# A change to a kernel

A Trainium2 kernel in Tile. Each change is traced through the code before it is run; then its result is given, and at the end why.

## The inputs

From the reference program:

~~~python
D_MODEL = 2048
BATCH = 1
SEQ = 512
DEPTH = 1
N_DN_HEADS = 6
DN_HEAD_DIM = 128
DN_WIDTH = N_DN_HEADS * DN_HEAD_DIM
DN_QKV_WIDTH = 3 * DN_WIDTH
DN_CONV = 4
DN_CHUNK = 64
DT_MIN = 0.001
DT_MAX = 0.1
N_SWA_HEADS = 6
N_SWA_KV = 2
SWA_HEAD_DIM = 128
SWA_WIDTH = N_SWA_HEADS * SWA_HEAD_DIM
SWA_KV_WIDTH = N_SWA_KV * SWA_HEAD_DIM
WINDOW = 128
SWA_BLOCK = 128
MEM_LEN = 256
N_MEM_HEADS = 4
MEM_HEAD_DIM = 128
MEM_WIDTH = N_MEM_HEADS * MEM_HEAD_DIM
N_BUCKETS = 32
MAX_DISTANCE = 128
N_BRANCHES = 3
D_FF = 4 * D_MODEL
EPS = 1e-6
IN_SIZES = [DN_QKV_WIDTH, DN_WIDTH, N_DN_HEADS, N_DN_HEADS,
            SWA_WIDTH, SWA_KV_WIDTH, SWA_KV_WIDTH, MEM_WIDTH, N_BRANCHES * D_MODEL]
IN_WIDTH = sum(IN_SIZES)
IN_SPLITS = [int(v) for v in np.cumsum(IN_SIZES[:-1])]
kernel_name = "hybrid_gdn_swa_memxattn_layer"
_first_inputs = setup_inputs
~~~

The reference program's inputs, by name, type and shape:

~~~text
x: float32 [1, 512, 2048]
mem: float32 [1, 256, 2048]
attn_norm_w: float32 [1, 2048]
w_in: float32 [1, 2048, 11020]
dn_conv_w: float32 [1, 4, 2304]
dn_A_log: float32 [1, 6]
dn_dt_bias: float32 [1, 6]
dn_out_norm_w: float32 [1, 128]
swa_q_norm_w: float32 [1, 128]
swa_k_norm_w: float32 [1, 128]
swa_sinks: float32 [1, 6]
rel_bias: float32 [32, 6]
mem_norm_w: float32 [1, 2048]
w_mem_kv: float32 [1, 2048, 1024]
xq_norm_w: float32 [1, 128]
xk_norm_w: float32 [1, 128]
p_dn: float32 [1, 768, 2048]
p_swa: float32 [1, 768, 2048]
p_mem: float32 [1, 512, 2048]
w_out: float32 [1, 2048, 2048]
mlp_norm_w: float32 [1, 2048]
w_mlp_up: float32 [1, 2048, 8192]
w_mlp_down: float32 [1, 8192, 2048]
~~~

## The kernel

This version passes the check below. Parts that the changes do not touch are left out, as marked.

~~~python
from contextlib import ExitStack
import concourse.bass as bass
import concourse.tile as tile
from concourse import mybir
from concourse._compat import with_exitstack
F32 = mybir.dt.float32
F32R = mybir.dt.float32r
BF16 = mybir.dt.bfloat16
AF = mybir.ActivationFunctionType
ALU = mybir.AluOpType
AX = mybir.AxisListType
P = 128
D = 2048
S = 512
NT = S // P
KT = D // P
NH = 6
HD = 128
DFF = 8192
EPS = 1e-6
NEG = -1.0e30
COL_DN = 0
COL_BA = 3072
COL_SQ = 3084
COL_SK = 3852
COL_SV = 4108
COL_MQ = 4364
COL_G = 4876
SCALE = HD ** -0.5
N_SLOTS = 75
YA, YB, YC, YX, YM = 10, 9, 5, 4, 14
RAWS = 4
SEVEN = (
# ... lines 34 to 42 left out
def tile_layer(ctx: ExitStack, tc: tile.TileContext, a, out: bass.AP):
    nc = tc.nc
    const = ctx.enter_context(tc.tile_pool(name="const", bufs=1))
    st = ctx.enter_context(tc.tile_pool(name="st", bufs=1))
    big = ctx.enter_context(tc.tile_pool(name="big", bufs=1))
    wp = ctx.enter_context(tc.tile_pool(name="wp", bufs=1))
    dram = ctx.enter_context(tc.tile_pool(name="dram", bufs=1, space=bass.MemoryType.DRAM))
    pacc = ctx.enter_context(tc.tile_pool(name="pacc", bufs=4, space=bass.MemoryType.PSUM))
    psm = ctx.enter_context(tc.tile_pool(name="psm", bufs=4, space=bass.MemoryType.PSUM))
    def T(name, dt=F32, shape=(P, 512)):
        return big.tile(list(shape), dt, tag="T", bufs=N_SLOTS, name=name)
    def acc_tile(name):
        return pacc.tile([P, 512], F32, tag="acc", name=name)
    def sm(name, shape=(P, 512)):
        return psm.tile(list(shape), F32, tag="sm", name=name)
    def small(name, n, tag=None, bufs=2):
        return st.tile([P, n], F32, tag=tag or name, bufs=bufs, name=name)
    def junk(n):
        return st.tile([P, n], BF16, tag="jk", bufs=2, padded_shape=[P, 512], name="jk")
    ident = const.tile([P, P], F32, name="ident")
    nc.scalar.dma_start(out=ident, in_=a["c_mat"][:, 0:P])
    vm = T("vm", shape=(P, P))
    nc.gpsimd.memset(vm, 0.0)
    nc.scalar.dma_start(out=vm[0:16], in_=a["mem_norm_w"].rearrange("o (r c) -> (o r) c", c=P))
    mem_p = [[T("xm") for _ in range(4)] for _ in range(2)]
    def mem_load(c):
        for t in range(2):
            nc.sync.dma_start(out=mem_p[t][c], in_=a["mem"][0, t * P:(t + 1) * P, c * 512:(c + 1) * 512])
# ... lines 71 to 73 left out
    vmem = const.tile([P, 16], F32, name="vmem")
    nc.vector.tensor_copy(out=vmem, in_=vps[:, 0:16])
    mhalf = const.tile([P, 16], F32, name="mhalf")
    nc.gpsimd.memset(mhalf, -0.5)
    def rsqrt(out_ap, in_ap, n):
        nc.gpsimd.tensor_tensor(out=out_ap, in0=in_ap, in1=mhalf[:, :n], op=ALU.pow)
    def wload(src, n):
        raw = wp.tile([P, 2, n], F32, tag="raw", bufs=RAWS, padded_shape=[P, 2, 512], name="raw")
        if len(src.shape) == 3:
            nc.sync.dma_start(out=raw, in_=src)
        else:
            for k in range(2):
                nc.sync.dma_start(out=raw[:, k, :].rearrange("p (a b) -> p a b", b=src.shape[3]), in_=src[:, k])
        return wsplit(raw, n)
    def wsplit(raw, n):
        hi = wp.tile([P, 2, n], F32R, tag="whi", bufs=3, padded_shape=[P, 2, 512], name="whi")
        nc.scalar.copy(out=hi, in_=raw)
        lo = wp.tile([P, 2, n], F32R, tag="wlo", bufs=3, padded_shape=[P, 2, 512], name="wlo")
        nc.vector.tensor_tensor(out=lo, in0=raw, in1=hi.bitcast(F32), op=ALU.subtract)
        return hi, lo
    def rows(w, k0, c0, n):
        return w[k0:k0 + 2 * P, c0:c0 + n].rearrange("(k p) c -> p k c", p=P)
    last_mm = [None]
    def mm3(ps, l_hi, l_lo, r_hi, r_lo, first, last):
        nc.tensor.matmul(ps, lhsT=l_hi, rhs=r_hi, start=first, stop=False)
        nc.tensor.matmul(ps, lhsT=l_hi, rhs=r_lo, start=False, stop=False)
        last_mm[0] = nc.tensor.matmul(ps, lhsT=l_lo, rhs=r_hi, start=False, stop=last)
    def feat_major(srcs, act, nacc):
        accs = [acc_tile("fa") for _ in range(nacc)]
        ng_ = len(srcs)
        for g, s in enumerate(srcs):
            hi, lo = wload(s, nacc * P)
            for j in range(nacc):
                for k in range(2):
                    ah, al = act[2 * g + k]
                    c = slice(j * P, (j + 1) * P)
                    mm3(accs[j], hi[:, k, c], lo[:, k, c], ah, al, g == 0 and k == 0, g == ng_ - 1 and k == 1)
                pump()
        return accs
    def tok_major(srcs, act, n, ntok):
        accs = [acc_tile("ta") for _ in range(ntok)]
        ng_ = len(srcs)
        for g, s in enumerate(srcs):
            hi, lo = wload(s, n)
            for t in range(ntok):
                for k in range(2):
                    ah, al = act[2 * g + k]
                    c = slice(t * P, (t + 1) * P)
                    mm3(accs[t][:, :n], ah[:, c], al[:, c], hi[:, k, :], lo[:, k, :], g == 0 and k == 0, g == ng_ - 1 and k == 1)
                pump()
        return accs
    def split_evac(ps, w_ap, hi, lo):
        nc.scalar.activation(out=hi, in_=ps, func=AF.Copy, scale=w_ap)
        nc.vector.scalar_tensor_tensor(out=lo, in0=ps, scalar=w_ap, in1=hi.bitcast(F32), op0=ALU.mult, op1=ALU.subtract)
    w_in = a["w_in"][0]
    bg = []
    def pump(width=3):
        for gen in bg[:width]:
            with tc.issue_after(last_mm[0].ins):
                if next(gen, "end") == "end":
                    bg.remove(gen)
    def start(gen):
        bg.append(gen)
        return gen
    def finish(*gens):
        while any(g in bg for g in gens):
            pump()
    hm = []
    def mem_transposed(kp):
        hh = T("hm_h", F32R, (P, 2, 256))
        hl = T("hm_l", F32R, (P, 2, 256))
        ps = sm("tr", (P, 2, 256))
        for k in range(2):
            kt = 2 * kp + k
            for t in range(2):
                nc.tensor.transpose(ps[:, k, t * P:(t + 1) * P], mem_p[t][kt // 4][:, (kt % 4) * P:(kt % 4 + 1) * P], ident)
        for k in range(2):
            kt = 2 * kp + k
            split_evac(ps[:, k, :], vmem[:, kt:kt + 1], hh[:, k, :], hl[:, k, :])
            hm.append((hh[:, k, :], hl[:, k, :]))
    w_kv = a["w_mem_kv"][0]
    def kv_chunk(c0, on_group):
        accs = [acc_tile("kv") for _ in range(2)]
        for g in range(8):
            on_group(g)
            hi, lo = wload(rows(w_kv, 256 * g, c0, 512), 512)
            for t in range(2):
                for k in range(2):
                    ah, al = hm[2 * g + k]
                    c = slice(t * P, (t + 1) * P)
                    mm3(accs[t], ah[:, c], al[:, c], hi[:, k, :], lo[:, k, :], g == 0 and k == 0, g == 7 and k == 1)
                pump()
        return accs
    x_p = [[T("xx") for _ in range(4)] for _ in range(4)]
    def first(g):
        if g in (0, 2, 4):
            mem_load(g // 2 + 1)
        if g == 3:
            late_constants()
        if g >= 4:
            for c in range(4):
                nc.sync.dma_start(out=x_p[g - 4][c], in_=a["x"][0, (g - 4) * P:(g - 3) * P, c * 512:(c + 1) * 512])
        mem_transposed(g)
    vcol = const.tile([P, P], F32, name="vcol")
    wk_swa = const.tile([P, 1], F32, name="wk_swa")
    wk_mem = const.tile([P, 1], F32, name="wk_mem")
    def late_constants():
        vrow = T("vrow", shape=(P, P))
        nc.gpsimd.memset(vrow, 0.0)
        nc.scalar.dma_start(out=vrow[0:16], in_=a["attn_norm_w"].rearrange("o (r c) -> (o r) c", c=P))
        nc.scalar.dma_start(out=vrow[32:48], in_=a["mlp_norm_w"].rearrange("o (r c) -> (o r) c", c=P))
# ... lines 185 to 193 left out
    cm = const.tile([P, 5, P], F32, name="cm")
    nc.scalar.dma_start(out=cm, in_=a["c_mat"][:, P:].rearrange("p (a b) -> p a b", a=5))
    anti, tri, strict, sel0, sel1 = [cm[:, i, :] for i in range(5)]
    cc = const.tile([P, 5, 64], F32, name="cc")
    nc.scalar.dma_start(out=cc, in_=a["c_blk"].rearrange("p (a b) -> p a b", a=5))
    tri_c, strict_c, lev4, lev5, low16 = [cc[:, i, :] for i in range(5)]
    cw = const.tile([P, 4], F32, name="cw")
    nc.scalar.dma_start(out=cw, in_=a["c_sel"])
    tri_r = const.tile([P, P], F32R, name="tri_r")
    strict_r = const.tile([P, P], F32R, name="strict_r")
    nc.vector.tensor_copy(out=tri_r, in_=tri)
    nc.vector.tensor_copy(out=strict_r, in_=strict)
    brow = const.tile([P, 3, NH], F32, name="brow")
    for i, n in enumerate(("dn_A_log", "dn_dt_bias", "swa_sinks")):
        nc.scalar.dma_start(out=brow[:, i, :], in_=a[n][0].partition_broadcast(P))
    eye16 = const.tile([32, 256], F32, name="eye16")
    nc.scalar.dma_start(out=eye16, in_=a["c_eye"])
    ones = const.tile([P, 2], F32, name="ones")
    nc.gpsimd.memset(ones, 1.0)
    hT = []
    def x_norm():
        pieces = []
        for t in range(4):
            row = []
            ss = small("ss_x", 4)
            for c in range(4):
                xt = x_p[t][c]
                nc.scalar.activation(out=junk(512), in_=xt, func=AF.Square, accum_out=ss[:, c:c + 1])
                row.append(xt)
                if c % 2:
                    yield
# ... lines 225 to 229 left out
            for c in range(4):
                nc.vector.tensor_scalar(out=row[c], in0=row[c], scalar1=ri, scalar2=None, op0=ALU.mult)
            pieces.append(row)
            yield
        for _ in range(YX):
            yield
        for kt in range(KT):
# ... lines 237 to 241 left out
            split_evac(ps.rearrange("p t c -> p (t c)"), vcol[:, kt:kt + 1], hh, hl)
            hT.append((hh, hl))
            if kt % 2:
                yield
    kmT = [T("kmT", shape=(P, 2, 256)) for _ in range(2)]
    rmem = const.tile([P, 2], F32, name="rmem")
    def mem_post():
# ... lines 249 to 259 left out
        for t in range(2):
# ... lines 261 to 268 left out
            nc.vector.tensor_tensor(out=m4, in0=m4, in1=rk.unsqueeze(2).broadcast_to([P, 4, P]), op=ALU.mult)
            mkn.append(m4)
            yield
        for _ in range(4):
# ... lines 273 to 281 left out
    for t in range(2):
        m = T("mk_sb")
        nc.scalar.copy(out=m, in_=mk[t])
        mk_sb.append(m)
    xn = start(x_norm())
    mp_ = start(mem_post())
    mvp = kv_chunk(512, lambda g: pump(1))
    mv = []
    for t in range(2):
        m = T("mv")
        nc.scalar.activation(out=m, in_=mvp[t], func=AF.Copy, scale=rmem[:, t:t + 1])
        mv.append(m)
    finish(xn)
    toep = []
    def rel_tiles():
        oh = T("oh", shape=(P, 384))
        nc.scalar.dma_start(out=oh, in_=a["c_hot"])
        ng = T("ng", shape=(P, 384))
        nc.scalar.dma_start(out=ng, in_=a["c_neg"])
        rel = T("rel", shape=(P, P))
        nc.gpsimd.memset(rel, 0.0)
        nc.scalar.dma_start(out=rel[:32, :NH], in_=a["rel_bias"])
        yield
        bps = sm("bps", (P, 384))
        nc.tensor.matmul(bps, lhsT=rel, rhs=oh, start=True, stop=True)
        ev = T("ev", shape=(P, 384))
        nc.vector.tensor_tensor(out=ev, in0=bps, in1=ng, op=ALU.add)
        scr = dram.tile([NH, 384], F32, name="scr")
# ... lines 310 to 312 left out
        for hp in range(NH // 2):
            rv = T("rv", shape=(P, 2, 256))
            for j in range(2):
                base = scr[2 * hp + j, :]
                nc.scalar.dma_start(out=rv[:, j, :], in_=bass.AP(tensor=base.tensor, offset=base.offset, ap=[[1, P], [1, 256]]))
            rvs.append(rv)
        yield
        for hp in range(NH // 2):
            tps = sm("tps", (P, 2, 256))
            for j in range(2):
                nc.tensor.matmul(tps[:, j, :], lhsT=anti, rhs=rvs[hp][:, j, :], start=True, stop=True)
            tt = T("toep", shape=(P, 2, 256))
            nc.vector.tensor_copy(out=tt, in_=tps)
            toep.extend([tt[:, 0, :], tt[:, 1, :]])
# ... lines 327 to 329 left out
    for g in range(8):
        raw = wp.tile([P, 2, 268], F32, tag="raw", bufs=RAWS, padded_shape=[P, 2, 512], name="raw")
# ... lines 332 to 334 left out
        for t in range(4):
            for k in range(2):
                ah, al = hT[2 * g + k]
                c = slice(t * P, (t + 1) * P)
                mm3(accs[t][:, :268], ah[:, c], al[:, c], hi[:, k, :], lo[:, k, :], g == 0 and k == 0, g == 7 and k == 1)
        pump()
    bak = []
    for t in range(4):
        b_ = T("bak_sb", shape=(P, 268))
        nc.scalar.copy(out=b_, in_=accs[t][:, :268])
        bak.append(b_)
    beta = const.tile([P, 4, NH], F32, name="beta")
    gg = const.tile([P, 4, NH], F32, name="gg")
    eg = const.tile([P, 4, 4, NH], F32, name="eg")
    gr_ = const.tile([P, 4, NH], F32R, name="gr")
    gr = gr_.bitcast(F32)
    gl = const.tile([P, 4, NH], F32, name="gl")
    expG, expL, gc = eg[:, 0], eg[:, 1], (eg[:, 2], eg[:, 3])
    kT = [T("kT") for _ in range(2)]
    def th_(name):
        return small(name, 24, bufs=1).rearrange("p (t h) -> p t h", t=4)
    def decay():
        bb, xa, na = th_("bb"), th_("xa"), th_("na")
# ... lines 358 to 388 left out
        for i, m in enumerate((tri, strict, sel0, sel1)):
            nc.tensor.matmul(gps[:, i, :], lhsT=m, rhs=gflat, start=True, stop=True)
        nc.scalar.activation(out=eg, in_=gps.rearrange("p i (t h) -> p i t h", h=NH), func=AF.Exp)
        yield
    def win_keys():
        kns = []
        for t in range(4):
# ... lines 396 to 402 left out
            nc.vector.tensor_tensor(out=kn, in0=kn, in1=rk.unsqueeze(2).broadcast_to([P, 2, P]), op=ALU.mult)
            kns.append(kn)
            yield
        yield
# ... lines 407 to 417 left out
    for t in range(4):
        if t % 2 == 0:
            v = T("vS", shape=(P, 2, 256))
        nc.scalar.copy(out=v[:, t % 2, :], in_=v4[t][:, :256])
        vS.append(v[:, t % 2, :])
    oT = {}
    def bc(x):
        return x.unsqueeze(2).broadcast_to([P, 4, P])
    def bc64(x):
        return x.unsqueeze(2).broadcast_to([P, 4, 64])
    def bm64(m):
        return m.unsqueeze(1).broadcast_to([P, 4, 64])
    def q_stats(qt):
        sq = T("sq")
        nc.scalar.activation(out=sq, in_=qt, func=AF.Square)
        sp = sm("sp", (P, 4))
        for t in range(4):
            nc.tensor.matmul(sp[:, t:t + 1], lhsT=sq[:, t * P:(t + 1) * P], rhs=ones[:, 0:1], start=True, stop=True)
        ms = small("q_ms", 4, bufs=3)
        nc.vector.tensor_scalar(out=ms, in0=sp, scalar1=1.0 / HD, scalar2=EPS, op0=ALU.mult, op1=ALU.add)
        rq = small("q_r", 4, bufs=3)
        rsqrt(rq, ms, 4)
        nc.vector.tensor_scalar(out=rq, in0=rq, scalar1=SCALE, scalar2=None, op0=ALU.mult)
        return rq
    def swa_head(h, qt):
        g = h // 3
# ... lines 444 to 446 left out
        for b in range(2):
            lp = sm("lp", (P, 2, 256))
            lg = T("lg", shape=(P, 2, 256))
            for j in range(2):
                n = 2 * b + j
                qs = qt[:, n * P:(n + 1) * P]
                if n == 0:
                    nc.tensor.matmul(lp[:, j, P:], lhsT=qs, rhs=kT[g][:, 0:P], start=True, stop=True)
                    nc.gpsimd.memset(lg[:, j, 0:P], NEG)
                    nc.vector.scalar_tensor_tensor(out=lg[:, j, P:], in0=lp[:, j, P:], scalar=rq[:, n:n + 1], in1=toep[h][:, P:], op0=ALU.mult, op1=ALU.add)
                else:
                    nc.tensor.matmul(lp[:, j, :], lhsT=qs, rhs=kT[g][:, (n - 1) * P:(n + 1) * P], start=True, stop=True)
                    nc.vector.scalar_tensor_tensor(out=lg[:, j, :], in0=lp[:, j, :], scalar=rq[:, n:n + 1], in1=toep[h], op0=ALU.mult, op1=ALU.add)
            mx = small("mx", 2, bufs=4)
            nc.vector.tensor_reduce(out=mx, in_=lg, axis=AX.X, op=ALU.max)
            nc.vector.tensor_scalar(out=mx, in0=mx, scalar1=brow[:, 2, h:h + 1], scalar2=-1.0, op0=ALU.max, op1=ALU.mult)
            sums = small("sums", 2, bufs=4)
            for j in range(2):
                nc.scalar.activation(out=lg[:, j, :], in_=lg[:, j, :], func=AF.Exp, bias=mx[:, j:j + 1], accum_out=sums[:, j:j + 1])
            es = small("es", 2, bufs=4)
            nc.scalar.activation(out=es, in_=mx, func=AF.Exp, bias=brow[:, 2, h:h + 1])
            nc.vector.tensor_tensor(out=sums, in0=sums, in1=es, op=ALU.add)
            nc.vector.reciprocal(out=sums, in_=sums)
            nc.vector.tensor_tensor(out=lg, in0=lg, in1=sums.unsqueeze(2).broadcast_to([P, 2, 256]), op=ALU.mult)
            yield
            yield
            yield
            pt = sm("pt", (P, 4, P))
            ptS = T("ptS", shape=(P, 4, P))
            i0 = 1 if b == 0 else 0
            for i in range(i0, 4):
                nc.tensor.transpose(pt[:, i, :], lg[:, i // 2, (i % 2) * P:(i % 2 + 1) * P], ident)
            nc.scalar.copy(out=ptS[:, i0:, :], in_=pt[:, i0:, :])
            yield
            ops = sm("o_ps", (P, 256))
            for j in range(2):
                n = 2 * b + j
                oc = ops[:, j * P:(j + 1) * P]
                if n > 0:
                    nc.tensor.matmul(oc, lhsT=vS[n - 1][:, g * P:(g + 1) * P], rhs=ptS[:, 2 * j, :], start=True, stop=False)
                nc.tensor.matmul(oc, lhsT=vS[n][:, g * P:(g + 1) * P], rhs=ptS[:, 2 * j + 1, :], start=(n == 0), stop=True)
            if o is None:
                o = T("oT")
            nc.scalar.copy(out=o[:, b * 256:(b + 1) * 256], in_=ops)
            yield
        oT["s", h] = o
    def mem_head(h, qt):
        rq = q_stats(qt)
        yield
        o = None
        for b in range(2):
            lp = sm("lp", (P, 2, 256))
            for j in range(2):
                t = 2 * b + j
                nc.tensor.matmul(lp[:, j, :], lhsT=qt[:, t * P:(t + 1) * P], rhs=kmT[h // 2][:, h % 2, :], start=True, stop=True)
            mx = small("mx", 2, bufs=4)
            nc.vector.tensor_reduce(out=mx, in_=lp, axis=AX.X, op=ALU.max)
            nc.vector.scalar_tensor_tensor(out=mx, in0=mx, scalar=-1.0, in1=rq[:, 2 * b:2 * b + 2], op0=ALU.mult, op1=ALU.mult)
            sums = small("sums", 2, bufs=4)
            lg = T("lg", shape=(P, 2, 256))
            for j in range(2):
                t = 2 * b + j
                nc.scalar.activation(out=lg[:, j, :], in_=lp[:, j, :], func=AF.Exp, scale=rq[:, t:t + 1], bias=mx[:, j:j + 1], accum_out=sums[:, j:j + 1])
            nc.vector.reciprocal(out=sums, in_=sums)
            nc.vector.tensor_tensor(out=lg, in0=lg, in1=sums.unsqueeze(2).broadcast_to([P, 2, 256]), op=ALU.mult)
            yield
            yield
            yield
            pt = sm("pt", (P, 4, P))
            ptS = T("ptS", shape=(P, 4, P))
            for i in range(4):
                nc.tensor.transpose(pt[:, i, :], lg[:, i // 2, (i % 2) * P:(i % 2 + 1) * P], ident)
            nc.scalar.copy(out=ptS, in_=pt)
            yield
            ops = sm("o_ps", (P, 256))
            for j in range(2):
                for m in range(2):
                    nc.tensor.matmul(ops[:, j * P:(j + 1) * P], lhsT=mv[m][:, h * P:(h + 1) * P], rhs=ptS[:, 2 * j + m, :], start=(m == 0), stop=(m == 1))
            if o is None:
                o = T("oT")
            nc.scalar.copy(out=o[:, b * 256:(b + 1) * 256], in_=ops)
            yield
        oT["m", h] = o
    def queries(c0, heads, need):
        accs = feat_major([rows(w_in, 256 * g, c0, len(heads) * P) for g in range(8)], hT, len(heads))
        finish(*need)
        for j, nm in enumerate(heads):
            qt = T("qt")
            nc.scalar.copy(out=qt, in_=accs[j])
            start((swa_head if nm[0] == "s" else mem_head)(int(nm[1]), qt))
    queries(COL_MQ, ("m0", "m1", "m2", "m3"), (mp_,))
    def dn_head(h, raws, z, zg):
        cv = []
        def t4(x):
            return x.rearrange("p (t c) -> p t c", t=4)
        nc.vector.tensor_tensor(out=z, in0=z, in1=zg, op=ALU.mult)
        WQ = [T("WQ", shape=(P, 2, 256)) for _ in range(2)]
        qv = [w_.rearrange("p t (a c) -> p t a c", a=4)[:, :, ::3, :] for w_ in WQ]
        kv_ = [w_.rearrange("p t (a c) -> p t a c", a=4)[:, :, 1:3, :] for w_ in WQ]
        def r4(y, i):
            return y[:, i * 256:(i + 1) * 256].rearrange("p (t a c) -> p t a c", t=2, a=2)
        for j in range(3):
            ti = j * NH + h
            w = [vcol[:, 48 + 18 * k + ti:49 + 18 * k + ti] for k in range(4)]
            raw = raws[j]
            c = T("conv")
            cv.append(c)
            nc.vector.tensor_scalar(out=c, in0=raw, scalar1=w[3], scalar2=None, op0=ALU.mult)
            for k in (2, 1, 0):
                d = 3 - k
                nc.vector.scalar_tensor_tensor(out=c[:, d:], in0=raw[:, :S - d], scalar=w[k], in1=c[:, d:], op0=ALU.mult, op1=ALU.add)
            nc.scalar.activation(out=raw, in_=c, func=AF.Sigmoid)
            if j == 2:
                nc.vector.tensor_tensor(out=c, in0=c, in1=raw, op=ALU.mult)
            else:
                for i in range(2):
                    nc.vector.tensor_tensor(out=(qv, kv_)[j][i], in0=r4(c, i), in1=r4(raw, i), op=ALU.mult)
            yield
        v = cv[2]
        def kt_(t, c=None):
            b0 = 64 if c is None else 64 + 64 * c
            return WQ[t // 2][:, t % 2, b0:b0 + (P if c is None else 64)]
        gt = T("gt", F32R, (P, 2, 4, 64))
        gs = T("gs", F32R, (P, 2, 4, 64))
        for i, part in enumerate((gr, gl)):
            nc.gpsimd.tensor_tensor(out=gt[:, i], in0=bm64(tri_c), in1=bc64(part[:, :, h]), op=ALU.mult)
            nc.gpsimd.tensor_tensor(out=gs[:, i], in0=bm64(strict_c), in1=bc64(part[:, :, h]), op=ALU.mult)
        sq = raws[0]
        for i in range(2):
            nc.scalar.activation(out=r4(sq, i), in_=qv[i], func=AF.Square)
        kp = sm("kp", (P, 4, P))
        for t in range(4):
            nc.tensor.transpose(kp[:, t, :], kt_(t), ident)
        ss = small("dn_ss", 8)
        for t in range(4):
            nc.scalar.activation(out=junk(P), in_=kp[:, t, :], func=AF.Square, accum_out=ss[:, 4 + t:5 + t])
        kd = T("kd", shape=(P, 4, P))
        nc.vector.tensor_tensor(out=kd, in0=kp, in1=bc(expL[:, :, h]), op=ALU.mult)
        vp = sm("vp", (P, 4, P))
        for t in range(4):
            nc.tensor.transpose(vp[:, t, :], v[:, t * P:(t + 1) * P], ident)
        V2 = T("V2", shape=(P, 4, P))
        nc.scalar.copy(out=V2, in_=vp)
        yield
        sp = sm("sp", (P, 4))
        for t in range(4):
            nc.tensor.matmul(sp[:, t:t + 1], lhsT=sq[:, t * P:(t + 1) * P], rhs=ones[:, 0:1], start=True, stop=True)
        nc.vector.tensor_copy(out=ss[:, 0:4], in_=sp)
        nc.vector.tensor_scalar(out=ss, in0=ss, scalar1=EPS, scalar2=None, op0=ALU.add)
        r = small("dn_r", 8)
        rsqrt(r, ss, 8)
        fq = small("dn_fq", 4, bufs=3)
        nc.vector.tensor_scalar(out=fq, in0=r[:, 0:4], scalar1=SCALE, scalar2=None, op0=ALU.mult)
        rb = small("dn_rb", 4)
        nc.vector.tensor_tensor(out=rb, in0=r[:, 4:8], in1=beta[:, :, h], op=ALU.mult)
        r2b = small("dn_r2b", 4)
        nc.vector.tensor_tensor(out=r2b, in0=rb, in1=r[:, 4:8], op=ALU.mult)
        nr2bg = small("dn_nr2bg", 4, bufs=3)
        nc.vector.scalar_tensor_tensor(out=nr2bg, in0=r2b, scalar=-1.0, in1=expG[:, :, h], op0=ALU.mult, op1=ALU.mult)
        yield
        dp = sm("dp", (P, 2, 256))
        for i in range(2):
            nc.tensor.matmul(dp[:, 0, :], lhsT=tri_r, rhs=gs[:, i].rearrange("p t c -> p (t c)"), start=(i == 0), stop=(i == 1))
        for i in range(2):
            nc.tensor.matmul(dp[:, 1, :], lhsT=strict_r, rhs=gt[:, i].rearrange("p t c -> p (t c)"), start=(i == 0), stop=(i == 1))
        E = raws[1].rearrange("p (a t c) -> p a t c", a=2, t=4)
        nc.scalar.activation(out=E, in_=dp.rearrange("p a (t c) -> p a t c", t=4), func=AF.Exp)
        EL, EP = E[:, 0], E[:, 1]
        nc.gpsimd.tensor_tensor(out=EL, in0=EL, in1=bc64(r2b), op=ALU.mult)
        nc.gpsimd.tensor_tensor(out=EP, in0=EP, in1=bm64(tri_c), op=ALU.mult)
        nc.vector.tensor_tensor(out=V2, in0=V2, in1=bc(rb), op=ALU.mult)
        yield
        kk = sm("kk", (P, 2, 4, 64))
        for t in range(4):
            for c in range(2):
                rs = slice(64 * c, 64 * c + 64)
                ks = kt_(t, c)
                nc.tensor.matmul(kk[rs, 0, t, :], lhsT=ks, rhs=ks, start=True, stop=True)
                nc.tensor.matmul(kk[rs, 1, t, :], lhsT=ks, rhs=qv[t // 2][:, t % 2, c, :], start=True, stop=True)
        LL = cv[0].rearrange("p (a t c) -> p a t c", a=2, t=4)
        L = LL[:, 0]
        nc.vector.tensor_tensor(out=L, in0=kk[:, 0], in1=EL, op=ALU.mult)
        ml = EL
        nc.vector.tensor_tensor(out=ml, in0=L, in1=bm64(low16), op=ALU.mult)
        lc = small("dn_lc", 64)
        nc.vector.tensor_reduce(out=lc.rearrange("p (t c) -> p t c", t=4), in_=ml.rearrange("p t (b c) -> p t c b", b=4), axis=AX.X, op=ALU.add)
        sc = dram.tile([4, P, 16], F32, tag="sc1", bufs=2, name="sc1")
        nc.scalar.dma_start(out=sc.rearrange("t i c -> i t c"), in_=lc.rearrange("p (t c) -> p t c", t=4))
        lb = zg[0:32, 0:256]
        nc.scalar.dma_start(out=lb, in_=sc.rearrange("t (b r) c -> (t b) (r c)", r=16))
        PT = EP
        nc.vector.tensor_tensor(out=PT, in0=kk[:, 1], in1=EP, op=ALU.mult)
        for _ in range(YB):
            yield
        X = zg[0:32, 256:512]
        nc.vector.tensor_copy(out=X, in_=eye16)
        X3 = X.rearrange("p (r c) -> p r c", r=16)
        L3 = lb.rearrange("p (r c) -> p r c", r=16)
        for j in range(15):
            n, m = 15 - j, j + 1
            tmp = st.tile([32, 64], F32, tag="xt", bufs=2, name="xt")
            t3 = tmp[:, :n * m].rearrange("p (r c) -> p r c", c=m)
            nc.vector.tensor_tensor(out=t3, in0=L3[:, j + 1:, j:j + 1].broadcast_to([32, n, m]), in1=X3[:, j:j + 1, 0:m].broadcast_to([32, n, m]), op=ALU.mult)
            nc.vector.tensor_tensor(out=X3[:, j + 1:, 0:m], in0=X3[:, j + 1:, 0:m], in1=t3, op=ALU.subtract)
            if j in (2, 5, 8, 11):
                yield
        sc = dram.tile([32, 256], F32, tag="sc2", bufs=2, name="sc2")
        nc.scalar.dma_start(out=sc, in_=X)
        tcm = small("dn_tc", 64)
        nc.scalar.dma_start(out=tcm.rearrange("p (t c) -> p t c", t=4), in_=sc.rearrange("(t b) (r c) -> (b r) t c", t=4, r=16))
        for _ in range(YA):
            yield
        TR = cv[1].rearrange("p (a t c) -> p a t c", a=2, t=4)
        Tm, R = TR[:, 0], TR[:, 1]
        nc.gpsimd.tensor_tensor(
            out=Tm.rearrange("p t (b c) -> p t b c", b=4),
            in0=tcm.rearrange("p (t c) -> p t c", t=4).unsqueeze(2).broadcast_to([P, 4, 4, 16]),
            in1=cw.unsqueeze(1).unsqueeze(3).broadcast_to([P, 4, 4, 16]),
            op=ALU.mult,
        )
        Lm4, Lm5 = ml, LL[:, 1]
        nc.gpsimd.tensor_tensor(out=Lm4, in0=L, in1=bm64(lev4), op=ALU.mult)
        nc.gpsimd.tensor_tensor(out=Lm5, in0=L, in1=bm64(lev5), op=ALU.mult)
        yield
        yield
        def bmm(ps, lt, rh):
            for t in range(4):
                for c in range(2):
                    rs = slice(64 * c, 64 * c + 64)
                    nc.tensor.matmul(ps[rs, t, :], lhsT=lt[rs, t, :], rhs=rh(rs, t), start=True, stop=True)
        up = sm("up", (P, 4, 64))
        bmm(up, Tm, lambda rs, t: ident[rs, rs])
        nc.scalar.copy(out=R, in_=up)
        yield
        yield
        for l, Lm in ((4, Lm4), (5, Lm5)):
            xps = sm("xps", (P, 4, 64))
            bmm(xps, Lm, lambda rs, t: R[rs, t, :])
            Xm = Lm
            nc.scalar.copy(out=Xm, in_=xps)
            yield
            yy = sm("yy", (P, 2, 4, 64))
            bmm(yy[:, 0], Tm, lambda rs, t: Xm[rs, t, :])
            if l == 4:
                bmm(yy[:, 1], Xm, lambda rs, t: Tm[rs, t, :])
                nc.vector.tensor_tensor(out=R, in0=R, in1=yy[:, 0], op=ALU.subtract)
                nc.vector.tensor_tensor(out=Tm, in0=Tm, in1=yy[:, 1], op=ALU.subtract)
            else:
                nc.vector.tensor_tensor(out=R, in0=R, in1=yy[:, 0], op=ALU.subtract)
            yield
        yield
        o_tok = t4(v)
        so = small("dn_so", 4, bufs=3)
        Sst = None
        for t in range(4):
            for c in range(2):
                rs = slice(64 * c, 64 * c + 64)
                ro = slice(64 - 64 * c, 128 - 64 * c)
                if Sst is None:
                    tmp = V2[rs, t, :]
                else:
                    ps1 = sm("ps1", (P, P))
                    nc.tensor.matmul(ps1, lhsT=WQ[t // 2][:, t % 2, 128 * c:128 * c + 128], rhs=Sst, start=True, stop=True)
                    tmp = V2[rs, t, :]
                    nc.vector.scalar_tensor_tensor(out=tmp, in0=ps1[ro, :], scalar=nr2bg[rs, t:t + 1], in1=tmp, op0=ALU.mult, op1=ALU.add)
                    nc.scalar.activation(out=o_tok[rs, t, :], in_=ps1[rs, :], func=AF.Copy, scale=expG[rs, t, h:h + 1])
                    yield
                dps = sm("dps", (P, P))
                nc.tensor.matmul(dps[rs, :], lhsT=R[rs, t, :], rhs=tmp, start=True, stop=True)
                dt_ = st.tile([P, P], F32, tag="delta", bufs=3, name="delta")
                delta = dt_[rs, :]
                nc.scalar.copy(out=delta, in_=dps[rs, :])
                yield
                if not (t == 3 and c == 1):
                    ps2 = sm("ps2", (P, P))
                    nc.tensor.matmul(ps2, lhsT=kd[rs, t, :], rhs=delta, start=True, stop=True)
                    Sn = st.tile([P, P], F32, tag="state", bufs=4, name="state")
                    if Sst is None:
                        nc.vector.tensor_copy(out=Sn, in_=ps2)
                    else:
                        nc.vector.scalar_tensor_tensor(out=Sn, in0=Sst, scalar=gc[c][:, t, h:h + 1], in1=ps2, op0=ALU.mult, op1=ALU.add)
                    Sst = Sn
                ps3 = sm("ps3", (P, P))
                nc.tensor.matmul(ps3[rs, :], lhsT=PT[rs, t, :], rhs=delta, start=True, stop=True)
                if t == 0 and c == 0:
                    nc.scalar.copy(out=o_tok[rs, t, :], in_=ps3[rs, :])
                else:
                    nc.vector.tensor_tensor(out=o_tok[rs, t, :], in0=o_tok[rs, t, :], in1=ps3[rs, :], op=ALU.add)
                yield
            nc.scalar.activation(out=junk(P), in_=o_tok[:, t, :], func=AF.Square, accum_out=so[:, t:t + 1])
        f2 = small("dn_f2", 4)
        nc.vector.tensor_tensor(out=f2, in0=fq, in1=fq, op=ALU.mult)
        nc.vector.tensor_tensor(out=f2, in0=f2, in1=so, op=ALU.mult)
        nc.vector.tensor_scalar(out=f2, in0=f2, scalar1=1.0 / HD, scalar2=EPS, op0=ALU.mult, op1=ALU.add)
        ro_ = small("dn_ro", 4)
        rsqrt(ro_, f2, 4)
        nc.vector.tensor_tensor(out=ro_, in0=ro_, in1=fq, op=ALU.mult)
        nc.vector.tensor_tensor(out=o_tok, in0=o_tok, in1=bc(ro_), op=ALU.mult)
        for _ in range(YC):
            yield
        ofp = sm("ofp", (P, 4, P))
        for t in range(4):
            nc.tensor.transpose(ofp[:, t, :], o_tok[:, t, :], ident)
        nc.vector.scalar_tensor_tensor(out=z, in0=ofp.rearrange("p t c -> p (t c)"), scalar=vcol[:, 120:121], in1=z, op0=ALU.mult, op1=ALU.mult)
        oT["d", h] = z
    for h in range(NH):
        src = [w_in[256 * g:256 * (g + 1), 0:3072].rearrange("(k p) (a b) -> p k a b", p=P, b=768)[:, :, :, h * P:(h + 1) * P] for g in range(8)]
        accs = feat_major(src, hT, 4)
        finish(dc_)
        raws = []
        for j in range(3):
            raw = T("craw")
            nc.scalar.copy(out=raw, in_=accs[j])
            raws.append(raw)
        zg = T("zg")
        nc.scalar.activation(out=zg, in_=accs[3], func=AF.Sigmoid)
        z = T("oT")
        nc.scalar.copy(out=z, in_=accs[3])
        start(dn_head(h, raws, z, zg))
    queries(COL_SQ, ("s0", "s1", "s2", "s3"), (rt_, wk_))
    queries(COL_SQ + 512, ("s4", "s5"), ())
    merged = [None] * KT
    mT = [None] * KT
    for bi, (br, nk, pw, gi) in enumerate((("m", 4, a["p_mem"][0], 2), ("s", 6, a["p_swa"][0], 1), ("d", 6, a["p_dn"][0], 0))):
        while bg and any((br, k) not in oT for k in range(nk)):
            pump(3)
        ob = []
        for k in range(nk):
            hh = T("ob_h", F32R)
            hl = T("ob_l", F32R)
            nc.scalar.copy(out=hh, in_=oT[br, k])
            nc.vector.tensor_tensor(out=hl, in0=oT[br, k], in1=hh.bitcast(F32), op=ALU.subtract)
            ob.append((hh, hl))
        for jg in range(4):
            accs = feat_major([rows(w_in, 256 * g, COL_G + gi * D + jg * 512, 512) for g in range(8)], hT, 4)
            sg = []
            for j in range(4):
                s_ = T("sg")
                nc.scalar.activation(out=s_, in_=accs[j], func=AF.Sigmoid)
                sg.append(s_)
            accs = feat_major([rows(pw, 256 * g, jg * 512, 512) for g in range(nk // 2)], ob, 4)
            for j in range(4):
                kt = 4 * jg + j
                if bi == 0:
                    m = T("mg")
                    nc.vector.tensor_tensor(out=m, in0=accs[j], in1=sg[j], op=ALU.mult)
                    merged[kt] = m
                    continue
                nc.vector.tensor_tensor(out=sg[j], in0=accs[j], in1=sg[j], op=ALU.mult)
                nc.gpsimd.tensor_tensor(out=merged[kt], in0=merged[kt], in1=sg[j], op=ALU.add)
                if bi == 2:
                    hh = T("m_h", F32R)
                    hl = T("m_l", F32R)
                    nc.scalar.copy(out=hh, in_=merged[kt])
                    nc.vector.tensor_tensor(out=hl, in0=merged[kt], in1=hh.bitcast(F32), op=ALU.subtract)
                    mT[kt] = (hh, hl)
    w_out = a["w_out"][0]
    x1 = {}
    ssx = const.tile([P, 4, 4], F32, name="ssx")
    h2 = []
    for c in range(4):
        for t in range(4):
            xt = T("x1")
            nc.sync.dma_start(out=xt, in_=a["x"][0, t * P:(t + 1) * P, c * 512:(c + 1) * 512])
            x1[t, c] = xt
        accs = tok_major([rows(w_out, 256 * g, c * 512, 512) for g in range(8)], mT, 512, 4)
        for t in range(4):
            nc.vector.tensor_tensor(out=x1[t, c], in0=accs[t], in1=x1[t, c], op=ALU.add)
            nc.scalar.activation(out=junk(512), in_=x1[t, c], func=AF.Square, accum_out=ssx[:, t, c:c + 1])
        for k in range(4):
# ... lines 817 to 822 left out
            split_evac(ps.rearrange("p t c -> p (t c)"), vcol[:, 32 + kt:33 + kt], hh, hl)
            h2.append((hh, hl))
    r2 = const.tile([P, 4], F32, name="r2")
    nc.vector.tensor_reduce(out=r2, in_=ssx, axis=AX.X, op=ALU.add)
# ... lines 827 to 830 left out
    NE = 8
    nr2 = const.tile([P, 4], F32, name="nr2")
    nc.vector.tensor_scalar(out=nr2, in0=r2, scalar1=-1.0, scalar2=None, op0=ALU.mult)
    sgn = {1: (ALU.add, r2), -1: (ALU.subtract, nr2)}
    def up_steps(e_, u):
        for half in range(2):
            accs = [acc_tile("fa") for _ in range(4)]
            for g in range(8):
                hi, lo = wload(rows(w_up, 256 * g, e_ * 1024 + half * 512, 512), 512)
                for j in range(4):
                    for k in range(2):
                        ah, al = h2[2 * g + k]
                        c = slice(j * P, (j + 1) * P)
                        mm3(accs[j], hi[:, k, c], lo[:, k, c], ah, al, g == 0 and k == 0, g == 7 and k == 1)
                if g < 7:
                    yield
            for j in range(4):
                p_, k = 2 * half + j // 2, j % 2
                for h in range(2):
                    if k == 0:
                        u[p_, h] = T("u", shape=(P, 2, 256))
                    nc.scalar.activation(out=u[p_, h][:, k, :], in_=accs[j][:, h * 256:(h + 1) * 256], func=AF.Relu)
                    if k == 1:
                        nc.scalar.activation(out=u[p_, h], in_=u[p_, h], func=AF.Square)
            yield
    def split(src):
        hh = T("a_h", F32R, (P, 2, 256))
        hl = T("a_l", F32R, (P, 2, 256))
        nc.scalar.copy(out=hh, in_=src)
        nc.vector.tensor_tensor(out=hl, in0=src, in1=hh.bitcast(F32), op=ALU.subtract)
        return hh, hl
    def down_units(e_, u):
        for at, bt, ct in SEVEN:
            act = []
            for i in range(2):
                t0, k0, _ = at[0]
                src = u[2 * k0 + i, t0]
                if len(at) == 2:
                    t1, k1, s1 = at[1]
                    both = T("a_s", shape=(P, 2, 256))
                    nc.vector.tensor_tensor(out=both, in0=src, in1=u[2 * k1 + i, t1], op=sgn[s1][0])
                    src = both
                act.append(split(src))
            for c in range(2):
                accs = [sm("da") for _ in range(2)]
                for i in range(2):
                    raws = []
                    for k0, m0, _ in bt:
                        raw = wp.tile([P, 2, 512], F32, tag="raw", bufs=RAWS, name="raw")
                        nc.sync.dma_start(out=raw, in_=rows(w_dn, e_ * 1024 + k0 * 512 + i * 256, m0 * 1024 + c * 512, 512))
                        raws.append(raw)
                    if len(bt) == 2:
                        nc.vector.tensor_tensor(out=raws[0], in0=raws[0], in1=raws[1], op=sgn[bt[1][2]][0])
                    hi, lo = wsplit(raws[0], 512)
                    ah, al = act[i]
                    for t in range(2):
                        for k in range(2):
                            cs = slice(t * P, (t + 1) * P)
                            mm3(accs[t], ah[:, k, cs], al[:, k, cs], hi[:, k, :], lo[:, k, :], i == 0 and k == 0, i == 1 and k == 1)
                for t in range(2):
# ... lines 891 to 894 left out
    def merged_order(first_, second):
        live = [first_, second]
        while live:
            for gen in list(live):
                if next(gen, "end") == "end":
                    live.remove(gen)
# ... lines 901 to 909 left out
    for c in range(4):
        accs = [sm("da") for _ in range(4)]
        for g in range(4):
            hi, lo = wload(rows(w_dn, e_ * 1024 + 256 * g, c * 512, 512), 512)
            for t in range(4):
                for k in range(2):
                    ah, al = us[g, t // 2]
                    cs = slice((t % 2) * P, (t % 2 + 1) * P)
                    mm3(accs[t], ah[:, k, cs], al[:, k, cs], hi[:, k, :], lo[:, k, :], g == 0 and k == 0, g == 3 and k == 1)
        for t in range(4):
            nc.vector.scalar_tensor_tensor(out=x1[t, c], in0=accs[t], scalar=r2[:, t:t + 1], in1=x1[t, c], op0=ALU.mult, op1=ALU.add)
            nc.sync.dma_start(out=out[0, t * P:(t + 1) * P, c * 512:(c + 1) * 512], in_=x1[t, c])
def _constants():
# ... lines 923 to 926 left out
    same = (k // 64) == (i // 64)
# ... lines 928 to 938 left out
    def level(b):
        return (r // (2 * b) == c // (2 * b)) & (r % (2 * b) >= b) & (c % (2 * b) < b)
    c_blk = np.concatenate([r <= c, r > c, level(16), level(32), (r // 16 == c // 16) & (r > c)], axis=1)
    c_sel = r // 16 == np.arange(4)[None, :]
# ... lines 943 to 952 left out
    out = {"c_mat": c_mat, "c_blk": c_blk, "c_sel": c_sel, "c_eye": c_eye, "c_hot": c_hot, "c_neg": c_neg}
    return {n_: np.ascontiguousarray(v, dtype=np.float32) for n_, v in out.items()}
_INS = [
    "x", "mem", "attn_norm_w", "w_in", "dn_conv_w", "dn_A_log", "dn_dt_bias", "dn_out_norm_w",
# ... lines 957 to 959 left out
def kernel(**inputs):
# ... lines 961 to 967 left out
    for n, v in data.items():
        arrays[f"in_{n}_dram"] = v
        aps[n] = nc.dram_tensor(f"in_{n}_dram", v.shape, mybir.dt.from_np(v.dtype), kind="ExternalInput").ap()
    o = nc.dram_tensor("out_0_dram", (1, S, D), F32, kind="ExternalOutput").ap()
    with tile.TileContext(nc) as tc:
        tile_layer(tc, aps, o)
    r = _run(nc, [arrays], core_ids=[0])
    return r.results[0]["out_0_dram"]
~~~

## The check

Each version is built for the chip and then run in the instruction-level simulator with its race detector on. The run must end, and the outputs must be finite and agree with the reference within bounds. A version can fail by a data race, a semaphore race, a deadlock, NaN or inf, wrong values, a read of memory that it has not written, or a refusal by the build. The simulator fills memory that was never written with NaN and refuses most reads of bytes that still belong to an earlier tile. Tile gives a tile its slot at its first write; tiles of one tag take their slots in the order in which the code first writes them, while other ready work may be reordered; a deadlock over slots is found when the kernel is built.

## Change 1, to the kernel above

~~~diff
--- before.py
+++ after.py
@@ -535,6 +535,14 @@
             nc.scalar.copy(out=qt, in_=accs[j])
             start((swa_head if nm[0] == "s" else mem_head)(int(nm[1]), qt))
     queries(COL_MQ, ("m0", "m1", "m2", "m3"), (mp_,))
+    pads = []
+    for c in range(2):
+        pair = []
+        for i in range(6):
+            pd_ = const.tile([P, P], F32, name="pad")
+            nc.gpsimd.memset(pd_[64 - 64 * c:128 - 64 * c, :], 0.0)
+            pair.append(pd_)
+        pads.append(pair)
     def dn_head(h, raws, z, zg):
         cv = []
         def t4(x):
@@ -698,28 +706,30 @@
         o_tok = t4(v)
         so = small("dn_so", 4, bufs=3)
         Sst = None
+        def window(flat, t, c):
+            b0, at = (t - 1, 1) if c or t == 3 else (t, 0)
+            return flat[:, 256 + 64 * b0:384 + 64 * b0], slice(64 * at, 64 * at + 64)
         for t in range(4):
             for c in range(2):
                 rs = slice(64 * c, 64 * c + 64)
                 ro = slice(64 - 64 * c, 128 - 64 * c)
+                tmp, delta = [pads[c][2 * (h % 3) + i] for i in range(2)]
                 if Sst is None:
-                    tmp = V2[rs, t, :]
+                    nc.vector.tensor_copy(out=tmp[rs, :], in_=V2[rs, t, :])
                 else:
                     ps1 = sm("ps1", (P, P))
                     nc.tensor.matmul(ps1, lhsT=WQ[t // 2][:, t % 2, 128 * c:128 * c + 128], rhs=Sst, start=True, stop=True)
-                    tmp = V2[rs, t, :]
-                    nc.vector.scalar_tensor_tensor(out=tmp, in0=ps1[ro, :], scalar=nr2bg[rs, t:t + 1], in1=tmp, op0=ALU.mult, op1=ALU.add)
+                    nc.vector.scalar_tensor_tensor(out=tmp[rs, :], in0=ps1[ro, :], scalar=nr2bg[rs, t:t + 1], in1=V2[rs, t, :], op0=ALU.mult, op1=ALU.add)
                     nc.scalar.activation(out=o_tok[rs, t, :], in_=ps1[rs, :], func=AF.Copy, scale=expG[rs, t, h:h + 1])
                     yield
                 dps = sm("dps", (P, P))
-                nc.tensor.matmul(dps[rs, :], lhsT=R[rs, t, :], rhs=tmp, start=True, stop=True)
-                dt_ = st.tile([P, P], F32, tag="delta", bufs=3, name="delta")
-                delta = dt_[rs, :]
-                nc.scalar.copy(out=delta, in_=dps[rs, :])
+                lt, at = window(cv[1], t, c)
+                nc.tensor.matmul(dps, lhsT=lt, rhs=tmp, start=True, stop=True)
+                nc.scalar.copy(out=delta[rs, :], in_=dps[at, :])
                 yield
                 if not (t == 3 and c == 1):
                     ps2 = sm("ps2", (P, P))
-                    nc.tensor.matmul(ps2, lhsT=kd[rs, t, :], rhs=delta, start=True, stop=True)
+                    nc.tensor.matmul(ps2, lhsT=kd[:, t, :], rhs=delta, start=True, stop=True)
                     Sn = st.tile([P, P], F32, tag="state", bufs=4, name="state")
                     if Sst is None:
                         nc.vector.tensor_copy(out=Sn, in_=ps2)
@@ -727,11 +737,12 @@
                         nc.vector.scalar_tensor_tensor(out=Sn, in0=Sst, scalar=gc[c][:, t, h:h + 1], in1=ps2, op0=ALU.mult, op1=ALU.add)
                     Sst = Sn
                 ps3 = sm("ps3", (P, P))
-                nc.tensor.matmul(ps3[rs, :], lhsT=PT[rs, t, :], rhs=delta, start=True, stop=True)
+                lt, at = window(raws[1], t, c)
+                nc.tensor.matmul(ps3, lhsT=lt, rhs=delta, start=True, stop=True)
                 if t == 0 and c == 0:
-                    nc.scalar.copy(out=o_tok[rs, t, :], in_=ps3[rs, :])
+                    nc.scalar.copy(out=o_tok[rs, t, :], in_=ps3[at, :])
                 else:
-                    nc.vector.tensor_tensor(out=o_tok[rs, t, :], in0=o_tok[rs, t, :], in1=ps3[rs, :], op=ALU.add)
+                    nc.vector.tensor_tensor(out=o_tok[rs, t, :], in0=o_tok[rs, t, :], in1=ps3[at, :], op=ALU.add)
                 yield
             nc.scalar.activation(out=junk(P), in_=o_tok[:, t, :], func=AF.Square, accum_out=so[:, t:t + 1])
         f2 = small("dn_f2", 4)
~~~

### Trace

1. The diff, hunk by hunk.
 - Hunk 1, after `queries(COL_MQ, ...)`: 12 calls of `const.tile([P, P], F32, name="pad")` in a 2 x 6 loop. Each is followed by a Pool memset of half its partitions, and the handles are kept in `pads[c][i]`. Pool `const`, bufs=1, no `tag=`.
 - Hunk 2, in `dn_head`: new helper `window`. `tmp, delta` become pads `2*(h%3)` and `2*(h%3)+1` of side c. The first `tmp` is a copy of V2, and later ones are written to `tmp[rs, :]`. The `dps` matmul becomes full K and M, read at `at`. The st tag "delta" goes. The `ps2` lhsT becomes `kd[:, t, :]`.
 - Hunk 3: `ps3` becomes full K and M with a window of `raws[1]`, evacuated from `ps3[at, :]`.

2. Window indices. `cv[1]` is [P, 512]; `TR` views it as (a=2, t=4, c=64), so `R` block t is at columns 256+64t.
 - t=0,c=0: b0=0, at=0, columns 256..383, R0 and R1. Output rows 0-63 are R0.
 - t=0,c=1: b0=-1, at=1, columns 192..319, Tm block 3 and R0. Rows 64-127 are R0.
 - t=2,c=0: columns 384..511, rows 0-63 are R2.
 - t=3,c=0: b0=2, at=1, columns 384..511, rows 64-127 are R3.
 - t=3,c=1: b0=2, at=1, the same columns.
 No column reaches 512 or falls below 192, so nothing is out of bounds. For `raws[1]`, `E[:, 1]` (EP, reused as PT) is at columns 256..511 and column 192 is EL block 3, which holds ml and then Xm. All of these were written before the scan over both partition halves: by the Exp over all of `E`, by the Pool multiplies and by `nc.scalar.copy(out=Xm, in_=xps)`. The extra rows are finite values.

3. Does full contraction give the same sum? For c=0 the valid rows are 0-63, and the memset covers `64 - 0:128 - 0` = 64-127. For c=1 the memset covers 0-63. The writes `tmp[rs, :]` and `delta[rs, :]` touch only rs, so the other half stays zero and finite times zero adds nothing. `kd[:, t, :]` is written over all 128 partitions by `nc.vector.tensor_tensor(out=kd, ...)`. The arithmetic is right if each pad is its own storage.

4. Operands. `dps` and `ps3` are [P, P] fp32, 512 bytes in one bank, with start=True. At t=3,c=0 the copy reads PSUM partitions 64-127 and writes SBUF partitions 0-63. The statement with `in0=ps1[ro, :]` already crosses halves in that way. The add takes one PSUM input and one SBUF input, so neither the two-PSUM-input limit nor the two-SBUF-quadrant hazard of the Trainium skill's VectorE page applies. Pool memsets SBUF only. In `in0=ps1[ro, :], ... in1=V2[rs, t, :]` there is one PSUM tensor and one SBUF tensor.

5. Can heads h and h+3 mix values in a shared pad? A yield lies between the write of `tmp` and the matmul. `pump` advances only `bg[:width]` with width at most 3, and heads are appended in order. Head 3 enters the first three places only once head 0 has been removed. So at the trace level the two are never interleaved, and `h % 3` separates the three live heads.

6. Storage of the pads. How many slots do the 12 calls have? `const` is opened with `bufs=1`. Tiles with the same tag share the pool's bufs slots when the calls give no `bufs=` of their own, and without `tag=` the tag is the name, so tiles made in a loop under one name share. The calls give the same variable `pd_` and the same name "pad" 12 times, so by either name there is one tag and one slot of 512 bytes. Every other printed `const.tile` has a name of its own and is made once (`vmem`, `mhalf`, `vcol`, `tri_r`, ...). The many loop tiles that must coexist go through `T`, with `bufs=N_SLOTS`. Nothing printed gives the pads 12 slots.

7. Running the slot by hand.
 - c=0,i=0: the memset of pad A takes the only slot.
 - c=0,i=1: the memset of pad B is B's first write, so B must get the slot at that point. It waits for A's release, which depends on all accessors of A.
 - A is `pads[0][0]`: `tmp` of heads 0 and 3 at c=0. Its accessors are the writes and `dps` matmuls at t=0,1,2,3 of those heads.
 Could those run before B exists? Head 0, t=0, c=0: `nc.vector.tensor_copy(out=tmp[rs, :], in_=V2[rs, t, :])` and the `dps` matmul need only A. Next, `nc.scalar.copy(out=delta[rs, :], in_=dps[at, :])` writes B, which has no slot. `ps2` reads B as rhs, and `Sn` comes from `ps2`.
 - t=0,c=1 uses `pads[1][0]` and `pads[1][1]`, also unplaced.
 - t=1,c=0: `ps1` takes `rhs=Sst`, and the write of A follows from `ps1`. So this accessor of A needs `Sst`, hence B.

8. Does reordering open the ring? A's release waits for A's write at t=1. That waits for `Sst`, which waits for delta in B, and B waits for A's release. Every edge is a data dependency or the slot. Letting other ready work pass, or moving Pool work around the blocked memset, removes none of them. The cycle is present on every schedule.

9. Is there any space or refusal ahead of it? With one shared slot `const` grows by 512 bytes, while the st tag "delta" (3 x 512 bytes) disappears. SBUF use does not rise, so no lack of space comes first. The part of `_constants` and the other omitted lines do not touch the pads.

10. Weighing. The windows, zero halves, quadrants and head rotation all close. The one fault is that 12 simultaneously live tiles sit under one tag of a bufs=1 pool, and their first writes cannot all be placed. The forecast is a deadlock over the "pad" slot, found while the kernel is built and before any value is computed. The remaining doubt is only whether the default tag really merges these calls.

Verdict before the run: it deadlocks (chance of passing: 5 in 100).

### Result

The version deadlocked.

~~~text
DeadlockException: Deadlock detected!
Tile pad_1750 (needed by I-1751, InstMemset from kernel.py::543) is waiting for a slot of tag 'pad' (without tag= or offset=, a tile's tag is its name) of pool 'const' (bufs=1); all of that tag's slots are held by pad_1748.
Tile fa_3933 (needed by I-3944, InstMatmult from kernel.py::98) is waiting for a slot of tag 'acc' of pool 'pacc' (bufs=4); all of that tag's slots are held by fa_3323, fa_3324, fa_3325, fa_3326.
Tile whi_4228 (needed by I-4229, InstTensorCopy from kernel.py::90) is waiting for a slot of tag 'whi' (without tag= or offset=, a tile's tag is its name) of pool 'wp' (bufs=3); all of that tag's slots are held by whi_3940, whi_4073, whi_4177.
Tile raw_4476 (needed by I-4477, InstDMACopy from kernel.py::86) is waiting for a slot of tag 'raw' (without tag= or offset=, a tile's tag is its name) of pool 'wp' (bufs=4); all of that tag's slots are held by raw_4225, raw_4283, raw_4377, raw_4428.
If the tiles on a line above must be live at the same time, raise bufs= for their tag or give some of them another tag.
  line 983, in kernel: with tile.TileContext(nc) as tc:
~~~

## Trying a fix

Steps 6 and 7 found it: the line 543 memset needs pad_1750 while pad_1748 holds the one slot; the fa, whi and raw lines follow from that. Twelve slots need 6144 bytes, likely too many, so pads move into dead columns of `cv[1]` and `raws[1]`.

~~~diff
--- before.py
+++ after.py
@@ -536,12 +536,4 @@
             start((swa_head if nm[0] == "s" else mem_head)(int(nm[1]), qt))
     queries(COL_MQ, ("m0", "m1", "m2", "m3"), (mp_,))
-    pads = []
-    for c in range(2):
-        pair = []
-        for i in range(6):
-            pd_ = const.tile([P, P], F32, name="pad")
-            nc.gpsimd.memset(pd_[64 - 64 * c:128 - 64 * c, :], 0.0)
-            pair.append(pd_)
-        pads.append(pair)
     def dn_head(h, raws, z, zg):
         cv = []
@@ -707,4 +699,7 @@
         so = small("dn_so", 4, bufs=3)
         Sst = None
+        pads = [cv[1][:, 0:P], raws[1][:, 0:P]]
+        for c in range(2):
+            nc.gpsimd.memset(pads[c][64 - 64 * c:128 - 64 * c, :], 0.0)
         def window(flat, t, c):
             b0, at = (t - 1, 1) if c or t == 3 else (t, 0)
@@ -714,5 +709,5 @@
                 rs = slice(64 * c, 64 * c + 64)
                 ro = slice(64 - 64 * c, 128 - 64 * c)
-                tmp, delta = [pads[c][2 * (h % 3) + i] for i in range(2)]
+                tmp = delta = pads[c]
                 if Sst is None:
                     nc.vector.tensor_copy(out=tmp[rs, :], in_=V2[rs, t, :])
~~~

No pad tile remains and neither host tile lives longer. Columns 0 to 127 of `Tm` and `EL` are dead by the scan, while the windows start at column 192. `delta` may overwrite `tmp`, because it comes from the matmul that last reads `tmp`; the other half stays zero. Printed pools take about 211520 of about 212,800 bytes with tag "delta", so no space is added. The new risk is a later value fault in the windows, which looks small. Chance of passing: 88 in 100.

The patched version passed the check.

The run confirms that the patch cures the fault; it was not run on a chip. "follow from that" is unproven: the message does not link its lines. The space total counts printed tiles only, and left-out lines can only add to it. Without tag "delta" and with twelve pads it would be 216128 bytes, above the limit of about 212,800, but twelve slots were not run. Given up are zeroing once for all heads and separate `tmp` and `delta`; `tmp` at t+1 now waits for `ps3` at t. No other printed place needs mending.

## Why change 1 failed

The deciding rule comes from the message: a tile without `tag=` or `offset=` takes its name as its tag, and where the calls in a loop share that name and give no `bufs=` of their own, the pool's `bufs` then counts for the whole loop. Before the change `tmp` and `delta` had enough slots: `tmp` was a slice of `V2`, and `delta` was made afresh for each step under a tag with `bufs=3`.

On a chip. The build stops while the instructions are being ordered, so no program exists and nothing reaches a chip.

The trace in hindsight. The deciding step was 6, which counted 12 calls against one slot. Steps 7 and 8 then closed the ring through `rhs=Sst`, and both hold.

Recounted: the windows start at column 192 at the lowest and end at 511, and one 512-byte slot replaces three of 512 bytes.

The result settles the doubt left in step 10, whether the default tag merges the calls. The windows and zero halves of steps 2 and 3 remain in the patched version. The `h % 3` rotation of step 5 does not: each head now keeps its pads in its own tiles.

To carry over. When a change allocates tiles in a loop and keeps them all in a list, count the tiles that share a name or tag against `bufs`. Then check whether the earlier tile's last use depends on the later tile's first write.
